# A change to a kernel

A Trainium2 kernel in raw Bass. Each change is traced through the code before it is run; then its result is given, and at the end why.

## The inputs

From the reference program:

~~~python
D_MODEL = 1024
BATCH = 1
SEQ = 256
DEPTH = 2
DEC_BATCH = 8
DEC_SEQ = 8
PAST_LEN = 2048
PAGE_SIZE = 128
POOL_GROUPS = 4
POOL_GROUP_DIM = 128
POOL_WIDTH = POOL_GROUPS * POOL_GROUP_DIM
POOL_WINDOWS = (2, 4, 8, 16)
POOL_BUF = max(POOL_WINDOWS) - 1
POOL_OUT_GROUP = D_MODEL // POOL_GROUPS
CONV_WIDTH = 512
CONV_KERNEL = 31
CONV_BUF = CONV_KERNEL - 1
DN_HEADS = 4
DN_DK = 128
DN_DV = 128
DN_QK = DN_HEADS * DN_DK
DN_V = DN_HEADS * DN_DV
QKV_WIDTH = 2 * DN_QK + DN_V
SHORT_KERNEL = 4
SHORT_BUF = SHORT_KERNEL - 1
CHUNK = 64
N_BRANCH = 3
POOL_OFF = 0
CONV_A_OFF = POOL_OFF + POOL_WIDTH
CONV_B_OFF = CONV_A_OFF + CONV_WIDTH
QKV_OFF = CONV_B_OFF + CONV_WIDTH
Z_OFF = QKV_OFF + QKV_WIDTH
DNA_OFF = Z_OFF + DN_V
DNB_OFF = DNA_OFF + DN_HEADS
GATE_OFF = DNB_OFF + DN_HEADS
IN_COLS = GATE_OFF + N_BRANCH * D_MODEL
D_FF = 2816
N_EXPERTS = 8
TOP_K = 2
D_FF_EXPERT = 1408
N_DENSE = (DEPTH + 1) // 2
N_MOE = DEPTH // 2
DEEPNORM_ALPHA = (2 * DEPTH) ** 0.25
~~~

The reference program's inputs, by name, type and shape:

~~~text
x_prompt: float32 [1, 256, 1024]
x_sample: float32 [8, 8, 1024]
state_pool: float32 [2, 8, 15, 512]
state_conv: float32 [2, 8, 30, 512]
state_qkv_conv: float32 [2, 8, 3, 1536]
state_delta: float32 [2, 8, 4, 128, 128]
w_in: float32 [2, 1024, 6664]
w_pool: float32 [2, 4, 128, 256]
pool_scale: float32 [2, 1024]
w_dw: float32 [2, 31, 512]
b_dw: float32 [2, 512]
conv_ln_g: float32 [2, 512]
conv_ln_b: float32 [2, 512]
w_conv_out: float32 [2, 512, 1024]
w_short: float32 [2, 4, 1536]
a_log: float32 [2, 4]
dt_bias: float32 [2, 4]
dn_norm_g: float32 [2, 128]
w_dn_out: float32 [2, 512, 1024]
w_out: float32 [2, 1024, 1024]
ln1_g: float32 [2, 1024]
ln1_b: float32 [2, 1024]
ffn_wg: float32 [1, 1024, 2816]
ffn_wu: float32 [1, 1024, 2816]
ffn_wd: float32 [1, 2816, 1024]
w_router: float32 [1, 1024, 8]
b_router: float32 [1, 8]
moe_wg: float32 [1, 8, 1024, 1408]
moe_wu: float32 [1, 8, 1024, 1408]
moe_wd: float32 [1, 8, 1408, 1024]
ln2_g: float32 [2, 1024]
ln2_b: float32 [2, 1024]
~~~

## The kernel

This version passes the check below. Parts that the changes do not touch are left out, as marked.

~~~python
import numpy as np
DEPTH, D, SEQ, NSEQ, TS = 2, 1024, 256, 8, 8
T = SEQ + NSEQ * TS
KT = D // 128
H = 4
CK, SK_, PB = 31, 4, 15
CB, SB = CK - 1, SK_ - 1
FT = 11
NE = 8
CAP = 128
ALPHA = (2 * DEPTH) ** 0.25
# ... lines 12 to 18 stand in the diff
U_AB = N_QKV
U_POOL = U_AB + N_AB
U_Z = U_POOL + N_POOL
U_G = U_Z + N_Z
# ... lines 23 to 28 left out
NOUT = 6 + 1 + H
# ... lines 30 to 52 left out
def build(nc, io):
# ... lines 54 to 59 left out
    with ctx:
# ... lines 61 to 87 left out
        (G, EXT) = lay(TOP, ("G", [128, 24, T], f32))
        (cxp, cxs, pxp, pxs, E1) = lay(EXT, ("cxp", [128, H, CB + SEQ], f32), ("cxs", [128, H, NSEQ, CB + TS], f32),
                                       ("pxp", [128, H, PB + SEQ], f32), ("pxs", [128, H, NSEQ, PB + TS], f32))
        (Ss, E2) = lay(EXT, ("Ss", [128, H, NSEQ, 128], f32))
        (qxp, qxs, qh, qT, kT, vT, Z, S, oT, tp, ts, TEMP) = lay(
            max(E1, E2), ("qxp", [128, 2, SB + SEQ], f32), ("qxs", [128, 2, NSEQ, SB + TS], f32),
            ("qh", [128, 12, NSEQ, SB], f32),
            ("qT", [128, H, T], f32), ("kT", [128, H, T], f32), ("vT", [128, H, T], f32), ("Z", [128, H, T], f32),
            ("S", [128, H, 128], f32), ("oT", [128, H, T], f32),
            ("tp", [128, 12, SB], f32), ("ts", [128, 12, NSEQ, SB], f32))
        (NT, YY, vb, kb, eg, aT, decT, dif, cacc, XX, T1, NN, kd, yb, E3) = lay(
            TEMP, *[(n, [128, H, 128], f32) for n in ("NT", "YY", "vb", "kb", "eg", "aT", "decT")],
            ("dif", [128, H, T], f32),
            ("cacc", [128, H, T], f32), *[(n, [128, H, 128], f32) for n in ("XX", "T1", "NN", "kd")],
            ("yb", [128, 2, T], f32))
        gb, dec, uu, wT, vn, tt = XX, YY, XX, T1, NN, yb
        (vblk, _) = lay(E3 - size([1, 2, T]) - 4 * size([1, H, 128]), ("vblk", [64, NSEQ, 128], f32))
        (pw, _) = lay(max(E1, E2), ("pw", [128, 2, PB + SEQ], f32))
# ... lines 106 to 129 left out
        def sem(name):
            return ctx.enter_context(nc.semaphore(name))
        def C(name, rows=128):
            o, w = CON[name]
            return con[0:rows, o:o + w]
        def ones(rows=128, n=128):
# ... lines 136 to 141 left out
        def P(l, name, i=0):
            o, _ = PAR[name]
            return par[:, l, o + i:o + i + 1]
        def over(ap, n):
            return ap.unsqueeze(1).broadcast_to([ap.shape[0], n, ap.shape[1]])
        def along(ap, n):
            return ap.unsqueeze(2).broadcast_to([ap.shape[0], ap.shape[1], n])
        xa_in, xb_in, par_in, con_in, qh_in = sem("xa_in"), sem("xb_in"), sem("par_in"), sem("con_in"), sem("qh_in")
        state_in, ss_in, out_done = sem("state_in"), sem("ss_in"), sem("out_done")
        raw_in = [sem(f"raw_in{i}") for i in range(3)]
        w_hi, w_lo, unit_done = sem("w_hi"), sem("w_lo"), sem("unit_done")
        evict_act, evict_dve = sem("evict_act"), sem("evict_dve")
        hist_zero, vch, ach = sem("hist_zero"), sem("vch"), sem("ach")
        qc_done, qt_done, qs_done, sqr_done = sem("qc_done"), sem("qt_done"), sem("qs_done"), sem("sqr_done")
# ... lines 156 to 162 stand in the diff
        csig, csilu = sem("csig"), sem("csilu")
        split_hi, split_lo = sem("split_hi"), sem("split_lo")
# ... lines 165 to 171 stand in the diff
        f_hi, f_lo, f_done = sem("f_hi"), sem("f_lo"), sem("f_done")
        f_silu, f_uev, f_dev, f_h = sem("f_silu"), sem("f_uev"), sem("f_dev"), sem("f_h")
        f_hhi, f_hlo, acc_init = sem("f_hhi"), sem("f_hlo"), sem("acc_init")
        rt_done, rt_top, rt_exp, gx_made, gb_done, gb_copied = (
            sem("rt_done"), sem("rt_top"), sem("rt_exp"), sem("gx_made"), sem("gb_done"), sem("gb_copied"))
        xsum, asum, fsum, acc_summed = sem("xsum"), sem("asum"), sem("fsum"), sem("acc_summed")
        ab_made, ab_moved, rt_made, rt_moved = sem("ab_made"), sem("ab_moved"), sem("rt_made"), sem("rt_moved")
        pos_done, flag_made, gate_made = sem("pos_done"), sem("flag_made"), sem("gate_made")
        xt_mm, xt_act, xt_dve = sem("xt_mm"), sem("xt_act"), sem("xt_dve")
        m_raw = [sem(f"m_raw{i}") for i in range(MRAW)]
        m_hi, m_lop, m_lod, m_done = sem("m_hi"), sem("m_lop"), sem("m_lod"), sem("m_done")
        m_p, m_pt, m_ptc, m_gs = sem("m_p"), sem("m_pt"), sem("m_ptc"), sem("m_gs")
        m_g, m_xea, m_xev = sem("m_g"), sem("m_xea"), sem("m_xev")
        m_silu, m_h, m_t, m_thi, m_tlo = sem("m_silu"), sem("m_h"), sem("m_t"), sem("m_thi"), sem("m_tlo")
        m_yhi, m_ylo, m_sc, m_acc = sem("m_yhi"), sem("m_ylo"), sem("m_sc"), sem("m_acc")
        acc_ready = sem("acc_ready")
        block = ctx.enter_context(nc.Block())
        def rows(t):
            return 128 if t < 2 else 64
# ... lines 191 to 196 left out
        def evicted(l, g):
            k = GROUPS[g]
            return (evict_act if k == "act" else evict_dve), l * GROUPS.count(k) + GROUPS[:g + 1].count(k)
# ... lines 200 to 205 left out
        def products(t):
            n = [[(f"n{i}", "dve")] if t == 0 else [] for i in range(8)]
            out = n[4] + n[5] + [("gc", "act"), ("R", "dve")] + n[6] + n[7] + [("kt", "dve"), ("vt", "dve"), ("G", "dve"), ("NT", "act")]
            if t == 2:
                out = out[:4] + [("cm", "dve")] + out[4:] + [("cv", "act")]
            top = 5 if t < 2 else 2
            for s in range(1, top + 1):
                out += [(f"t{s}", "dve")] + (n[0] if s == 1 else n[3] if s == 2 else [])
                out += ([(f"x{s}", "dve")] if s < top else []) + (n[1] if s == 1 else [])
                out += [(f"y{s}", "dve")] + (n[2] if s == 1 else [])
                out += [("A", "dve")] if s == 2 else []
            if t < 2:
                out += [("u", "act"), ("w", "act")]
                for c in range(2):
                    out += [(f"p{c}", "dve"), (f"o{c}", "act"), (f"s{c}", "dve")]
            else:
                out += [("u", "act"), ("w", "act"), ("p", "dve"), ("v", "act"), ("o", "dve")]
                out += [("rs", "act")] + [(f"b{h}", "dve") for h in range(H)]
                out += [(f"s{h}{b}", "dve") for h in range(H) for b in range(2)]
            return out
# ... lines 226 to 232 left out
        def read(l, t, name):
            return consumed(number(l, t, name))
# ... lines 235 to 244 left out
        def shifts(l, w):
            return 16 * l + 8 * (w - 1)
        def router_next(l, w):
            return (l, w) == (DEPTH - 1, 1)
# ... lines 249 to 257 stand in the diff
            return FUNIT if i < MG + MU else D
        def pooled(n):
            return n % MN in MPOOL
        def m_rest(n):
# ... lines 262 to 269 left out
        STEPS = []
        def whole(u):
            return [("part", (u, p)) for p in range(4)] + [("unit", u)]
        for u in range(N_QKV):
            quarters = whole(u)
            STEPS += quarters[:2] + ([("ssq", u - 3)] if 3 <= u < 11 else []) + quarters[2:3]
            STEPS += ([("ab", 1)] if u == 5 else []) + quarters[3:]
            STEPS += ([("qact", u - 1)] if u else []) + [("qconv", u)]
            STEPS += [("ab", 0)] if u == 3 else []
            STEPS += [("root", 0)] if u == 10 else []
        fill = []
        for u in range(U_AB, U_YD - 2):
            if u == U_YP:
                fill += [("dsplit", 0), ("gap", 0), ("gap", 0)]
            if u == U_YC:
                fill += [("csplit", 0), ("gap", 0)]
            fill += whole(u)
            if U_AB <= u < U_POOL and (u - U_AB) % 2:
# ... lines 288 to 298 stand in the diff
        def weight(t, n):
            return WEIGHT.get(n[0], 1.0) * (LATE if t == 2 else 1.0)
        def ready(s):
            if s[0] == "pool":
                return ("unit", U_POOL + s[1][0]) in STEPS
            return s[1][1] > 0 or ("glu", s[1][0]) in STEPS
# ... lines 305 to 311 stand in the diff
                STEPS += [("cnorm", ("cv", "t1", "y1", "t2").index(n))]
            done += weight(t, n)
# ... lines 314 to 320 stand in the diff
        STEPS += [("osplit", H - 1)] + whole(U_YD - 1)
        for i in range(4):
            STEPS += whole(U_YD + i) + ([("mix", 2 * i - 2), ("mix", 2 * i - 1)] if i else [])
        STEPS += [("mix", 6), ("mix", 7)]
        for i in range(8):
            STEPS += ([("vblk", i // 2)] if i % 2 == 0 else []) + whole(U_WO + i) + [("delta", (2, f"s{i // 2}{i % 2}"))]
        STEPS += [("ln", 1)]
        @block.sync
        def _(sp):
            def load_block(l, b):
                n = l * NB + b
                if n >= 3:
                    m, c = divmod(n - 3, NB)
                    sp.wait_ge(w_lo, m * NU + min(2 * c + 2, NU))
                w = min(2, NU - 2 * b)
                sp.dma_start(raw[:, n % 3, 0:w, :], io["w_mix"][l, :, 2 * b:2 * b + w, :]).then_inc(raw_in[n % 3], 16)
            def load_experts(l):
                lo, hi = e_range(l)
                with sp.Fori(lo, hi) as e:
                    for i in range(FU):
                        sp.wait_ge(f_lo, e * FU + (i + 1))
                        k = KT if i < 2 * FT else FT
                        if l == 0:
                            o = i * UNIT if i < 2 * FT else 2 * FT * UNIT + (i - 2 * FT) * FUNIT
                            src = io["w_ffn"][bass.ds(e, 1), :, o:o + k * 128].rearrange("e p n -> p (e n)")
                            dst = fraw[:, i % 5, 0:k * 128]
                        else:
# ... lines 348 to 352 left out
                            src = w[:, o:o + k * n].rearrange("p (k n) -> p k n", n=n)[:, :, 128 * c:128 * c + 128]
                            dst = fraw[:, i % 5, 0:k * 128].rearrange("p (k n) -> p k n", n=128)
                        sp.dma_start(dst, src).then_inc(fraw_in[i % 5], 16)
            sp.dma_start(X[:, 0:4, :], io["x"][:, 0:4, :]).then_inc(xa_in, 16)
            for l in range(DEPTH):
                load_block(l, 0)
                if l == 0:
                    sp.dma_start(X[:, 4:8, :], io["x"][:, 4:8, :]).then_inc(xb_in, 16)
                    sp.dma_start(par[:, :, :], io["par"]).then_inc(par_in, 16)
                else:
                    sp.wait_ge(split_lo, x_split(l))
                sp.dma_start(qh[:, :, :, :], io["st_qkv"][l]).then_inc(qh_in, 16)
                load_block(l, 1)
                if l == 0:
                    for dst, src in ((con[:, :], io["con"]), (wrt[:, :, :], io["w_router"]), (brt[:, :], io["b_router"])):
                        sp.dma_start(dst, src).then_inc(con_in, 16)
                for dst, src in ((wab[:, :, :], io["w_ab"][l]), (cxs[:, :, :, :], io["st_conv"][l]),
                                 (pxs[:, :, :, :], io["st_pool"][l])):
                    sp.dma_start(dst, src).then_inc(state_in, 16)
                for b in range(2, NB):
                    load_block(l, b)
                    if b == (U_G + 20) // 2:
                        sp.wait_ge(glu_done, 4 * (l + 1))
                        sp.wait_ge(*evicted(l, U_Z))
                        sp.wait_ge(tails_done, 12 * (l + 1))
                        for dst, src in ((io["o_conv_p"][l], cxp[:, :, SEQ:]), (io["o_conv_s"][l], cxs[:, :, :, :]),
                                         (io["o_pool_p"][l], pxp[:, :, SEQ:]), (io["o_pool_s"][l], pxs[:, :, :, :]),
                                         (io["o_qkv_p"][l], tp[:, :, :]), (io["o_qkv_s"][l], ts[:, :, :, :])):
# ... lines 381 to 387 stand in the diff
                sp.wait_ge(*read(l, 1, "s1"))
                sp.dma_start(io["o_delta_p"][l], S[:, :, :]).then_inc(out_done, 16)
                for h in range(H):
                    sp.wait_ge(*read(l, 2, f"s{h}1"))
                    sp.dma_start(io["o_delta_s"][l, :, h], Ss[:, h, :, :]).then_inc(out_done, 16)
                sp.wait_ge(out_done, (l + 1) * NOUT * 16)
                sp.wait_ge(split_lo, split(l, "m", 7))
                if l == 0:
                    load_experts(l)
                else:
                    for n in range(MT):
                        if n >= MRAW:
                            sp.wait_ge(*m_rest(n - MRAW))
# ... lines 401 to 404 left out
                    with sp.If(overflow(sp)):
                        sp.wait_ge(m_acc, 4 * NE)
                        load_experts(l)
            for m in range(0, KT, 2):
                sp.wait_ge(aff_done, shifts(DEPTH, 1) - KT + m + 2)
                sp.dma_start(io["y"][:, m:m + 2, :], X[:, m:m + 2, :]).then_inc(out_done, 16)
            sp.wait_ge(out_done, (NOUT * DEPTH + KT // 2) * 16)
        @block.gpsimd
        def _(pool):
# ... lines 414 to 428 left out
            def tap(l, i, k):
                if k == 0:
                    return
                n = tap_at(l, i, k)
                pool.wait_ge(tap_made, n)
                pool.wait_ge(tap_added, n - 1)
                pool.tensor_tensor(cacc[:, i, :], cacc[:, i, :], G[:, 20 + n % 4, :], ALU.add).then_inc(tap_added, 1)
# ... lines 436 to 468 left out
        def _(act):
            steps = [0]
            def link(ins):
                steps[0] += 1
                ins.then_inc(ach, 1)
                act.wait_ge(ach, steps[0])
# ... lines 475 to 524 left out
            def part(l, u, p):
# ... lines 526 to 538 left out
            def tap(l, i, k):
                n = tap_at(l, i, k)
                if k == 0:
                    act.wait_ge(glu_done, l * 4 + i + 1)
                elif n > 4:
                    act.wait_ge(tap_added, n - 4)
                w = P(l, "w_dw", CK * i + k)
                dst = cacc[:, i, :] if k == 0 else G[:, 20 + n % 4, :]
                kw = {"bias": P(l, "b_dw", i)} if k == 0 else {}
                f = ACT.Identity if k == 0 else ACT.Copy
                act.activation(dst[:, 0:SEQ], cxp[:, i, k:k + SEQ], f, scale=w, **kw)
                ins = act.activation(dst[:, SEQ:T].rearrange("p (b t) -> p b t", b=NSEQ), cxs[:, i, :, k:k + TS], f,
                                     scale=w, **kw)
                ins.then_inc(tap_made, 1)
                if k == 0:
                    act.wait_ge(tap_made, n)
                    if n > 1:
                        act.wait_ge(tap_added, n - 1)
                    act.sem_inc(tap_added, 1)
# ... lines 558 to 586 left out
            def ln(l, w):
                k, n0 = 8, ln_at(l, w)
                src = (None, X, acc)[w]
# ... lines 590 to 630 left out
            def dsplit(l):
                act.wait_ge(unit_done, l * NU + U_YP)
                for i in range(4):
                    act.wait_ge(d_made, l * 8 + 2 * i + 2)
                    act.activation(Xh[:, 4 + i, :], dif[:, i, :], ACT.Copy).then_inc(split_hi, 1)
            def csplit(l):
                for m in range(4):
                    act.wait_ge(csilu, l * 4 + m + 1)
                    act.activation(Xh[:, m, :], cacc[:, m, :], ACT.Copy, scale=0.5).then_inc(split_hi, 1)
            def delta(l, t, name):
# ... lines 641 to 643 left out
                if dict(products(t)).get(name) == "act" or name == "R":
                    act.wait_ge(dmm, j + 1)
                inc = consumed(j)[0]
                if name == "cm":
                    act.wait_ge(z_done, 4 * (l + 1))
                    for m in range(4):
# ... lines 650 to 652 left out
                        act.activation(sq[:, m % 2, :], cacc[:, m, :], ACT.Square).then_inc(ln_sq, 1)
                elif name == "cv":
                    act.activation(std[:, :], b[:, 0:T], ACT.Sqrt, scale=1.0 / 512, bias=1e-5).then_inc(inc, 1)
                elif name == "rs":
                    act.activation(std[0:8, :], b[0:8, 0:T], ACT.Sqrt, scale=1.0 / 128, bias=1e-6).then_inc(inc, 1)
                elif name == "gc":
                    act.activation(sc[0:r, 3:5, t, :], b[0:r, 0:8].rearrange("p (a h) -> p a h", a=2), ACT.Copy)
                    act.activation(sc[0:r, 5, t, :], b[0:r, 0:4], ACT.Exp)
                    act.activation(gs[:, :, :], b[:, 16:48].rearrange("p (h n) -> p h n", h=H), ACT.Exp).then_inc(inc, 1)
                    act.wait_ge(dif_made, l * 3 + t + 1)
                    act.activation(sc[0:r, 7, t, :], sc[0:r, 7, t, :], ACT.Exp).then_inc(kdec_made, 1)
                elif name == "R":
                    act.activation(eg[:, :, 0:r], b4, ACT.Exp).then_inc(eg_made, 1)
                    act.wait_ge(arg_made, l * 3 + t + 1)
                    act.activation(dec[0:r, :, 0:r], dec[0:r, :, 0:r], ACT.Exp, scale=-1.0)
                    act.activation(decT[0:r, :, 0:r], decT[0:r, :, 0:r], ACT.Exp).then_inc(dec_made, 1)
                elif name == "NT":
                    act.activation(NT[0:r, :, 0:r], b4[0:r], ACT.Copy).then_inc(inc, 1)
# ... lines 671 to 677 left out
                elif name == "v":
                    act.activation(vn[0:r, :, :], b[0:r, :].rearrange("p (h n) -> p h n", h=H), ACT.Copy).then_inc(inc, 1)
# ... lines 680 to 683 left out
                elif name == "o":
                    act.wait_ge(*read(l, 2, "o"))
                    act.wait_ge(*read(l, 1, "o1"))
# ... lines 687 to 702 left out
            def ffn(l):
                lo, hi = e_range(l)
# ... lines 705 to 851 left out
        def _(pe):
# ... lines 853 to 856 left out
            def part(l, u, p):
                n = l * NU + u
                g = FIRST[u]
                hi, lo = Wh[:, n % 3, :], Wl[:, n % 3, :]
# ... lines 861 to 932 left out
            def delta(l, t, name):
# ... lines 934 to 975 left out
                elif name in ("kt", "vt"):
                    if name == "kt":
                        pe.wait_ge(*read(l, 0, "n7"))
                        pe.wait_ge(qs_done, (l + 1) * 12)
                    src = kT if name == "kt" else vT
                    for h in heads:
                        ins = pe.transpose(out4(h, r, 128), src[:, h, cs], C("ident"))
                elif name == "G":
                    for h in heads:
                        ins = pe.matmul(out4(h, r, r), kT[:, h, cs], kT[:, h, cs], start=True, stop=True)
                elif name == "A":
                    pe.wait_ge(*read(l, 0, "n3"))
                    for h in heads:
                        ins = pe.matmul(out4(h, r, r), kT[:, h, cs], qT[:, h, cs], start=True, stop=True)
                elif name == "NT":
                    pe.wait_ge(*read(l, t, "G"))
                    for h in heads:
                        ins = pe.transpose(out4(h, r, r), NN[0:r, h, 0:r], C("ident", r)[:, 0:r])
# ... lines 994 to 1005 stand in the diff
                        ins = pe.matmul(out4(h, r, r), a[0:r, h, 0:r], c[0:r, h, 0:r], start=True, stop=True)
                elif name == "u":
                    pe.wait_ge(*read(l, t, "y5" if t < 2 else "y2"))
                    for h in heads:
# ... lines 1010 to 1016 left out
                elif name in ("p0", "p1"):
                    c = int(name[1])
                    pe.wait_ge(*read(l, t, "w"))
                    if (t, c) == (0, 0):
                        pe.wait_ge(s_zero, l + 1)
                    else:
                        pe.wait_ge(*(read(l, t, "s0") if c else read(l, t - 1, "s1")))
# ... lines 1024 to 1201 left out
            def ffn(l):
                lo, hi = e_range(l)
# ... lines 1204 to 1251 left out
        def _(dve):
            steps = [0]
            def step(ins):
                steps[0] += 1
                ins.then_inc(vch, 1)
                return steps[0]
            def link(ins):
                dve.wait_ge(vch, step(ins))
            def seqs(ap):
                return ap.rearrange("p (b t) -> p b t", b=NSEQ)
            def qconv(l, i):
# ... lines 1263 to 1265 left out
                last = {}
                for k in range(SK_):
                    w = P(l, "w_short", SK_ * i + k)
                    for part in (0, 1):
                        src = qxp[:, s, k:k + SEQ] if part == 0 else qxs[:, s, :, k:k + TS]
# ... lines 1271 to 1287 left out
            def glu(l, i):
                dve.wait_ge(*evicted(l, U_AB + 2 * i + 1))
                link(dve.scalar_tensor_tensor(out=cxp[:, i, CB:], in0=std[:, 0:SEQ], scalar=1.0, in1=cxp[:, i, CB:],
                                              op0=ALU.add, op1=ALU.mult))
                dve.scalar_tensor_tensor(out=cxs[:, i, :, CB:], in0=seqs(std[:, SEQ:T]), scalar=1.0,
                                         in1=cxs[:, i, :, CB:], op0=ALU.add, op1=ALU.mult).then_inc(glu_done, 1)
            def z_silu(l, i):
                dve.wait_ge(*evicted(l, U_Z + i))
                dve.scalar_tensor_tensor(out=Z[:, i, :], in0=sq[:, i % 2, :], scalar=1.0, in1=Z[:, i, :],
                                         op0=ALU.add, op1=ALU.mult).then_inc(z_done, 1)
            def ab_part(l):
                a = PAR["dt"][0]
                dve.wait_ge(ab_copied, l + 1)
                dve.tensor_tensor(tmp3[:, 0, :, :], ab[:, :, 0:4], over(par[:, l, a:a + 4], 3), ALU.add).then_inc(ab_dve, 1)
                dve.wait_ge(ab_act, 3 * l + 3)
                dve.wait_ge(ab_dve, 2 * l + 1)
                link(dve.scalar_tensor_tensor(out=tmp3[:, 1, :, :], in0=tmp3[:, 0, :, :], scalar=0.0, in1=tmp3[:, 1, :, :],
                                              op0=ALU.max, op1=ALU.add))
                link(dve.scalar_tensor_tensor(out=sc[:, 0, :, :], in0=tmp3[:, 1, :, :], scalar=-1.0,
                                              in1=over(tmp3[:, 2, 0, :], 3), op0=ALU.mult, op1=ALU.mult))
                link(dve.tensor_scalar(sc[:, 1, :, :], sc[:, 1, :, :], 0.5, 0.5, ALU.mult, ALU.add))
                dve.tensor_scalar(sc[:, 2, :, :], sc[:, 1, :, :], 0.5, None, ALU.mult).then_inc(ab_dve, 1)
# ... lines 1310 to 1357 stand in the diff
                if w == 2:
                    wrest((l + 1) * NU)
                    wrest((l + 1) * NU + 1)
                dve.wait_ge(ln_sum, 2 * l + w)
                for m in range(k):
                    if w == 1:
                        dve.wait_ge(*evicted(l, FIRST[U_WO + m]))
                    else:
                        dve.wait_ge(acc_ready, l + 1)
                    dve.scalar_tensor_tensor(out=src[:, m, :], in0=PS[6][:, 0:T], scalar=-1.0 / (128 * k), in1=src[:, m, :],
                                             op0=ALU.mult, op1=ALU.add).then_inc(ln_cent, 1)
# ... lines 1369 to 1375 left out
                def shifted(m):
                    dve.wait_ge(ln_norm, n0 + m + 1)
                    dve.tensor_scalar(X[:, m, :], X[:, m, :], P(l, bias, m), None, ALU.add).then_inc(aff_done, 1)
                def rest(m):
                    dve.wait_ge(split_hi, split(l, "x1" if w == 1 else "x2", m))
                    dve.scalar_tensor_tensor(out=Xl[:, m, :], in0=X[:, m, :], scalar=P(l, bias, m),
                                             in1=Xh[:, m, :].bitcast(f32), op0=ALU.add, op1=ALU.subtract).then_inc(split_lo, 1)
# ... lines 1383 to 1402 left out
            def cnorm(l, stage):
                n0 = ln_at(l, 0)
                if stage == 0:
                    dve.wait_ge(*read(l, 2, "cv"))
                    dve.wait_ge(ln_cent, n0 + 4)
                    link(dve.reciprocal(rstd[:, :], std[:, :]))
                    for m in range(4):
                        dve.tensor_tensor(cacc[:, m, :], cacc[:, m, :], rstd[:, :], ALU.mult).then_inc(ln_norm, 1)
                if stage == 3:
                    for m in range(4):
                        dve.wait_ge(csig, l * 4 + m + 1)
                        dve.scalar_tensor_tensor(out=cacc[:, m, :], in0=sq[:, m % 2, :], scalar=1.0, in1=cacc[:, m, :],
                                                 op0=ALU.add, op1=ALU.mult).then_inc(csilu, 1)
            def dsplit(l):
                for i in range(4):
                    dve.wait_ge(split_hi, split(l, "d", i))
                    dve.tensor_tensor(Xl[:, 4 + i, :], dif[:, i, :], Xh[:, 4 + i, :].bitcast(f32), ALU.subtract)\
                        .then_inc(split_lo, 1)
            def csplit(l):
                for m in range(4):
                    dve.wait_ge(split_hi, split(l, "c", m))
# ... lines 1424 to 1429 stand in the diff
                n4 = {"kt": 128, "vt": 128, "p0": 128, "p1": 128, "s0": 128, "s1": 128}.get(name, r)
# ... lines 1431 to 1437 stand in the diff
                def lev(s, n="lev"):
                    o = CON[n][0] + 128 * s
                    return over(con[0:r, o:o + r], H)
                if name[0] == "n":
# ... lines 1442 to 1446 left out
                elif name == "rs":
                    dve.wait_ge(*read(l, t, "rs"))
                    dve.reciprocal(rstd[0:8, :], std[0:8, :]).then_inc(rms_inv, 1)
                elif name[0] == "b":
                    h = int(name[1])
                    dve.wait_ge(*read(l, 2, "o"))
                    dve.scalar_tensor_tensor(out=oT[:, h, :], in0=oT[:, h, :], scalar=P(l, "dn_g"), in1=b[:, 0:T],
                                             op0=ALU.mult, op1=ALU.mult).then_inc(inc, 1)
                elif name == "cm":
                    for m in range(4):
                        dve.wait_ge(*conved(l, m))
                        ins = dve.scalar_tensor_tensor(out=cacc[:, m, :], in0=b[:, 0:T], scalar=-1.0 / 512,
                                                       in1=cacc[:, m, :], op0=ALU.mult, op1=ALU.add)
                        if m < 3:
                            ins.then_inc(ln_cent, 1)
                    link(ins)
# ... lines 1463 to 1470 stand in the diff
                elif name == "R":
                    dve.wait_ge(eg_made, l * 3 + t + 1)
                    link(dve.tensor_tensor(decT[0:r, :, 0:r], b4[0:r], along(scal(3), r), ALU.subtract))
                    dve.tensor_scalar(dec[0:r, :, 0:r], decT[0:r, :, 0:r], 0.0, None, ALU.max).then_inc(inc, 1)
                    dve.tensor_scalar(decT[0:r, :, 0:r], decT[0:r, :, 0:r], 0.0, None, ALU.min).then_inc(arg_made, 1)
                elif name == "kt":
                    dve.wait_ge(kdec_made, l * 3 + t + 1)
                    dve.tensor_tensor(kb[0:r, :, :], b4[0:r], along(scal(6), 128), ALU.mult)
# ... lines 1479 to 1511 stand in the diff
                elif name in ("p0", "p1"):
# ... lines 1513 to 1518 stand in the diff
                        ins = dve.scalar_tensor_tensor(out=S[:, h, :], in0=S[:, h, :], scalar=gs[:, h, c:c + 1],
                                                       in1=b4[:, h, :], op0=ALU.mult, op1=ALU.add)
                    ins.then_inc(inc, 1)
                    dve.wait_ge(*read(l, t, name))
                elif name == "p":
                    dve.wait_ge(*read(l, t, "u"))
                    both = b[:, :].rearrange("p (h i a n) -> p h i a n", h=H, i=NSEQ, a=2)
                    at = [a.rearrange("p h (i n) -> p h i n", i=NSEQ) for a in (uu[:, :, 0:r], oT[:, :, cols(t)])]
                    dve.tensor_copy(at[1], both[:, :, :, 1, :])
                    dve.tensor_tensor(at[0], at[0], both[:, :, :, 0, :], ALU.subtract).then_inc(inc, 1)
                elif name == "o":
                    dve.wait_ge(*read(l, t, "p"))
                    dve.tensor_tensor(oT[:, :, cols(t)], oT[:, :, cols(t)], b4, ALU.add).then_inc(inc, 1)
                elif name == "v":
                    dve.wait_ge(*read(l, t, "v"))
# ... lines 1534 to 1538 left out
            def vblk_of(l, h):
                dve.wait_ge(dmm, number(l, 2, f"s{h}0"))
# ... lines 1541 to 1559 left out
            def part(l, u, p):
# ... lines 1561 to 1598 left out
            def ffn(l):
                lo, hi = e_range(l)
# ... lines 1601 to 1666 left out
            def experts(l):
# ... lines 1668 to 1692 left out
                def add(pair, m):
# ... lines 1694 to 1743 left out
            for m in range(KT):
                dve.wait_ge(split_hi, m + 1)
                dve.tensor_tensor(Xl[:, m, :], X[:, m, :], Xh[:, m, :].bitcast(f32), ALU.subtract).then_inc(split_lo, 1)
# ... lines 1747 to 1749 left out
            for l in range(DEPTH):
                for kind, x in STEPS:
# ... lines 1752 to 1760 left out
                        glu(l, x)
                    elif (kind, x) == ("ab", 1):
                        ab_part(l)
                    elif kind == "root":
# ... lines 1765 to 1772 stand in the diff
                        dsplit(l)
                    elif kind == "csplit":
                        csplit(l)
                    elif kind == "ln":
# ... lines 1777 to 1808 left out
def _constants():
# ... lines 1810 to 1824 left out
    lev = [((i >> (s + 1)) == (j >> (s + 1))) & ((i >> s) & 1 == 1) & ((j >> s) & 1 == 0) for s in range(6)]
# ... lines 1826 to 1830 left out
    put("before", np.tile((np.arange(NE)[None, :] < np.arange(NE)[:, None]).astype(np.float32).ravel(), (128, 1)))
# ... lines 1832 to 1834 left out
def kernel(**inputs):
# ... lines 1836 to 1867 left out
        for name, v in (("w_dw", _tiles(a["w_dw"][l]).transpose(0, 2, 1)), ("b_dw", _tiles(a["b_dw"][l])),
                        ("cg", _tiles(a["conv_ln_g"][l])), ("cb", _tiles(a["conv_ln_b"][l])),
                        ("w_short", _tiles(a["w_short"][l]).transpose(0, 2, 1)), ("pscale", _tiles(a["pool_scale"][l])),
                        ("dn_g", _tiles(a["dn_norm_g"][l])), ("ln1_g", _tiles(a["ln1_g"][l])), ("ln1_b", _tiles(a["ln1_b"][l])),
                        ("ln2_g", _tiles(a["ln2_g"][l])), ("ln2_b", _tiles(a["ln2_b"][l])),
                        ("a_log", np.tile(a["a_log"][l], (128, 1))), ("dt", np.tile(a["dt_bias"][l], (128, 1)))):
# ... lines 1874 to 1894 left out
    io = {k: nc.dram_tensor(k, v.shape, mybir.dt.from_np(v.dtype), kind="ExternalInput").ap() for k, v in arrays.items()}
    io |= {k: nc.dram_tensor(k, s, mybir.dt.float32, kind="ExternalOutput").ap() for k, s in outs.items()}
# ... lines 1897 to 1908 left out
~~~

## The check

Each version is built for the chip and then run in the instruction-level simulator with its race detector on. The run must end, and the outputs must be finite and agree with the reference within bounds. A version can fail by a data race, a semaphore race, a deadlock, NaN or inf, wrong values, a read of memory that it has not written, or a refusal by the build. The simulator fills memory that was never written with NaN and refuses most reads of bytes that still belong to an earlier tile.

## Change 1, to the kernel above

~~~diff
--- before.py
+++ after.py
@@ -12,7 +12,6 @@
 CHUNK = 64
 WINDOWS = (2, 4, 8, 16)
 GATE_OFF = 3592
-PTAP = 2
 UNIT = 1024
 FUNIT = FT * 128
 N_QKV, N_AB, N_POOL, N_Z, N_G, N_YP, N_YC, N_YD, N_WO = 12, 8, 4, 4, 24, 1, 4, 4, 8
@@ -156,7 +155,7 @@
         ssq_done, nrm_root, nrm_inv = sem("ssq_done"), sem("nrm_root"), sem("nrm_inv")
         tails_done = sem("tails_done")
         ab_done, ab_copied, ab_act, ab_dve = sem("ab_done"), sem("ab_copied"), sem("ab_act"), sem("ab_dve")
-        glu_done, conv_dve, tap_made, tap_added, z_done, d_made = sem("glu_done"), sem("conv_dve"), sem("tap_made"), sem("tap_added"), sem("z_done"), sem("d_made")
+        glu_done, tap_made, tap_added, z_done, d_made = sem("glu_done"), sem("tap_made"), sem("tap_added"), sem("z_done"), sem("d_made")
         ln_sum, ln_cent, ln_sq, ln_sqs = sem("ln_sum"), sem("ln_cent"), sem("ln_sq"), sem("ln_sqs")
         ln_std, ln_norm, aff_done, caff_done = sem("ln_std"), sem("ln_norm"), sem("aff_done"), sem("caff_done")
         yp_seen = sem("yp_seen")
@@ -165,7 +164,7 @@
         yp_done, mix_done = sem("yp_done"), sem("mix_done")
         dmm, d_act, d_dve = sem("dmm"), sem("d_act"), sem("d_dve")
         gb_made, dif_made, kdec_made, eg_made = sem("gb_made"), sem("dif_made"), sem("kdec_made"), sem("eg_made")
-        arg_made, dec_made, xy0_made = sem("arg_made"), sem("dec_made"), sem("xy0_made")
+        arg_made, dec_made, x0_made, y0_made = sem("arg_made"), sem("dec_made"), sem("x0_made"), sem("y0_made")
         s_zero, rms_sq, rms_sum, rms_inv, o_made = sem("s_zero"), sem("rms_sq"), sem("rms_sum"), sem("rms_inv"), sem("o_made")
         vblk_made = sem("vblk_made")
         fraw_in = [sem(f"fraw_in{i}") for i in range(5)]
@@ -249,9 +248,9 @@
         def sqs_at(l, w):
             return ln_at(l, w) - l - (w > 0)
         def conved(l, i):
-            return (conv_dve, l * PTAP + i + 1) if i < PTAP else (tap_added, tap_at(l, i, CK - 1))
+            return tap_added, tap_at(l, i, CK - 1)
         def tap_at(l, i, k):
-            return (l * (4 - PTAP) + i - PTAP) * CK + k + 1
+            return (4 * l + i) * CK + k + 1
         def e_range(l):
             return (0, 2) if l == 0 else (2, 2 + NE)
         def mwidth(i):
@@ -288,11 +287,10 @@
                 fill += [("glu", (u - U_AB) // 2)]
         STEPS += [("qact", 11)] + fill[:8]
         fill = fill[8:]
-        taps = [("tap", (i, k)) for i in range(PTAP) for k in range(CK)]
-        for i in range(4):
-            at = (2 * i + 3) * len(taps) // 11
-            taps[at:at] = [("pool", (i, 1)), ("pool", (i, 0))]
-        ptaps = [("ptap", (i, k)) for i in range(PTAP, 4) for k in range(CK)]
+        def pool_ops(i, part):
+            return WINDOWS[i].bit_length() + (2 if part == 0 else 0)
+        pools = [("pool", (i, part, s)) for i in range(4) for part in (1, 0) for s in range(pool_ops(i, part))]
+        ptaps = [("ptap", (i, k)) for i in range(4) for k in range(CK)]
         LATE = 1.14
         WEIGHT = {"t": 1.93, "x": 0.08, "y": 1.51, "u": 0.88, "w": 0.72, "p": 0.42,
                   "k": 1.18, "v": 1.42, "A": 0.07, "n": 0.38, "s": 1.08}
@@ -305,7 +303,7 @@
         CHAIN = [(t, n) for t, n, _ in PROD if n != "rs" and not (t == 2 and n[0] in "bs")]
         total, done = sum(weight(t, n) for t, n in CHAIN), 0.0
         early = sum(weight(t, n) for t, n in CHAIN if t < 2)
-        queues = [(fill, len(fill), 0.0, total), (taps, len(taps), 5.0, early), (ptaps, len(ptaps), 6, early)]
+        queues = [(fill, len(fill), 0.0, total), (pools, len(pools), 14.0, early), (ptaps, len(ptaps), 5, early)]
         for t, n in CHAIN:
             STEPS += [("delta", (t, n))]
             if t == 2 and n in ("cv", "t1", "y1", "t2"):
@@ -314,7 +312,8 @@
             for todo, count, lo, hi in queues:
                 while todo and count - len(todo) < count * (done - lo) / (hi - lo) and (todo is fill or ready(todo[0])):
                     STEPS += [todo.pop(0)]
-        assert not fill and not taps and not ptaps
+        assert not fill and not pools and not ptaps
+        assert STEPS.index(("pool", (3, 0, 5))) < STEPS.index(("dsplit", 0))
         STEPS += [("delta", (2, "rs"))] + whole(U_YD - 2)
         for i in range(H):
             STEPS += [("delta", (2, f"b{i}")), ("rms", i)] + ([("osplit", i - 1)] if i else [])
@@ -381,7 +380,6 @@
                             sp.dma_start(dst, src).then_inc(out_done, 16)
                     if b == (U_YP + 2) // 2:
                         sp.wait_ge(d_made, 8 * (l + 1))
-                        sp.wait_ge(*conved(l, PTAP - 1))
                         sp.wait_ge(*conved(l, 3))
                         sp.wait_ge(out_done, (l * NOUT + 6) * 16)
                         sp.dma_start(Ss[:, :, :, :], io["st_delta"][l]).then_inc(ss_in, 16)
@@ -994,12 +992,15 @@
                 elif name[0] == "t" :
                     s = int(name[1])
                     if s == 1:
-                        pe.wait_ge(xy0_made, l * 3 + t + 1)
+                        pe.wait_ge(x0_made, l * 3 + t + 1)
+                        pe.wait_ge(*read(l, t, "NT"))
                     else:
                         pe.wait_ge(*read(l, t, f"x{s - 1}"))
                     for h in heads:
                         ins = pe.matmul(out4(h, r, r), NT[0:r, h, 0:r], XX[0:r, h, 0:r], start=True, stop=True)
                 elif name[0] in "xy":
+                    if name[1] == "1":
+                        pe.wait_ge(y0_made, l * 3 + t + 1)
                     pe.wait_ge(*read(l, t, "t" + name[1]))
                     for h in heads:
                         a, c = (YY, T1) if name[0] == "x" else (T1, YY)
@@ -1310,48 +1311,38 @@
             def root(l):
                 dve.wait_ge(nrm_root, l + 1)
                 dve.reciprocal(rstd[0:8, :], std[0:8, :]).then_inc(nrm_inv, 1)
-            def pool(l, i, part):
-                w = WINDOWS[i]
-                dve.wait_ge(*evicted(l, U_POOL + i))
-                d = dif[:, i, :]
+            summed = [0]
+            def pool(l, i, part, s):
+                w, n = WINDOWS[i], PB + (SEQ if part == 0 else TS)
+                d, levels = dif[:, i, :], WINDOWS[i].bit_length() - 1
                 src = pxp[:, i, :] if part == 0 else pxs[:, i, :, :]
-                n = PB + (SEQ if part == 0 else TS)
                 def at(ap, a, b):
                     return ap[:, a:b] if part == 0 else ap[:, :, a:b]
                 bufs = [pw[:, q, :] if part == 0 else pw[:, q, 0:NSEQ * n].rearrange("p (b t) -> p b t", b=NSEQ)
                         for q in (0, 1)]
-                cur, step_, q = src, 1, 0
-                while step_ < w:
-                    lo = 2 * step_ - 1
-                    link(dve.tensor_tensor(at(bufs[q], lo, n), at(cur, lo, n), at(cur, lo - step_, n - step_), ALU.add))
-                    cur, step_, q = bufs[q], 2 * step_, 1 - q
-                out = d[:, 0:SEQ] if part == 0 else seqs(d[:, SEQ:T])
-                ins = dve.scalar_tensor_tensor(out=out, in0=at(cur, PB, n), scalar=1.0 / w, in1=at(src, PB, n),
-                                               op0=ALU.mult, op1=ALU.subtract)
-                if part == 0:
-                    link(ins)
+                whole_sum, spare = bufs[(levels - 1) % 2], pw[:, levels % 2, 0:16]
+                if s == 0:
+                    dve.wait_ge(*evicted(l, U_POOL + i))
+                    if l or i or part == 0:
+                        dve.wait_ge(d_made, l * 8 + 2 * i + (part == 0))
+                else:
+                    dve.wait_ge(vch, summed[0])
+                if s < levels:
+                    lo, cur = 2 ** (s + 1) - 1, bufs[(s - 1) % 2] if s else src
+                    ins = dve.tensor_tensor(at(bufs[s % 2], lo, n), at(cur, lo, n), at(cur, lo - 2 ** s, n - 2 ** s), ALU.add)
+                elif s == levels:
+                    out = d[:, 0:SEQ] if part == 0 else seqs(d[:, SEQ:T])
+                    ins = dve.scalar_tensor_tensor(out=out, in0=at(whole_sum, PB, n), scalar=1.0 / w, in1=at(src, PB, n),
+                                                   op0=ALU.mult, op1=ALU.subtract)
+                elif s == levels + 1:
                     o = CON["invcnt"][0] + 16 * i
-                    link(dve.tensor_tensor(pw[:, q, 0:16], cur[:, PB:PB + 16], con[:, o:o + 16], ALU.mult))
-                    ins = dve.tensor_tensor(d[:, 0:16], pw[:, q, 0:16], src[:, PB:PB + 16], ALU.subtract)
-                ins.then_inc(d_made, 1)
-                dve.wait_ge(d_made, l * 8 + 2 * i + (2 if part == 0 else 1))
-            last = {}
-            def tap(l, i, k):
-                w = P(l, "w_dw", CK * i + k)
-                for part in (0, 1):
-                    src = cxp[:, i, k:k + SEQ] if part == 0 else cxs[:, i, :, k:k + TS]
-                    out = cacc[:, i, 0:SEQ] if part == 0 else seqs(cacc[:, i, SEQ:T])
-                    if k == 0:
-                        if part == 0:
-                            dve.wait_ge(glu_done, l * 4 + i + 1)
-                        ins = dve.tensor_scalar(out, src, w, P(l, "b_dw", i), ALU.mult, ALU.add)
-                    else:
-                        dve.wait_ge(vch, last[part])
-                        ins = dve.scalar_tensor_tensor(out=out, in0=src, scalar=w, in1=out, op0=ALU.mult, op1=ALU.add)
-                    if k == CK - 1 and part:
-                        ins.then_inc(conv_dve, 1)
-                    else:
-                        last[part] = step(ins)
+                    ins = dve.tensor_tensor(spare, whole_sum[:, PB:PB + 16], con[:, o:o + 16], ALU.mult)
+                else:
+                    ins = dve.tensor_tensor(d[:, 0:16], spare, src[:, PB:PB + 16], ALU.subtract)
+                if s == pool_ops(i, part) - 1:
+                    ins.then_inc(d_made, 1)
+                else:
+                    summed[0] = step(ins)
             def ln(l, w):
                 k, n0 = 8, ln_at(l, w)
                 src = (None, X, acc)[w]
@@ -1424,6 +1415,12 @@
                     dve.scalar_tensor_tensor(out=Xl[:, m, :], in0=cacc[:, m, :], scalar=0.5,
                                              in1=Xh[:, m, :].bitcast(f32), op0=ALU.mult, op1=ALU.subtract)\
                         .then_inc(split_lo, 1)
+            def decays_along(l, t):
+                r = rows(t)
+                dve.wait_ge(ab_dve, 2 * l + 2)
+                if t:
+                    dve.wait_ge(*read(l, t - 1, "p1"))
+                dve.tensor_copy(gb[0:r, :, :], along(sc[0:r, 0, t, :], 128)).then_inc(gb_made, 1)
             def delta(l, t, name):
                 j, r = number(l, t, name), rows(t)
                 b = dbank(j)
@@ -1431,7 +1428,7 @@
                 b4 = b[:, 0:4 * n4].rearrange("p (h n) -> p h n", h=H)
                 p = "s" if t == 2 else "p"
                 inc = consumed(j)[0]
-                if dict(products(t))[name] == "dve":
+                if dict(products(t))[name] == "dve" and name != "A":
                     dve.wait_ge(dmm, j + 1)
                 def scal(i):
                     return sc[0:r, i, t, :]
@@ -1463,8 +1460,8 @@
                     dve.sem_inc(ln_cent, 1)
                     dve.sem_inc(inc, 1)
                 elif name == "gc":
-                    dve.wait_ge(ab_dve, 2 * l + 2)
-                    dve.tensor_copy(gb[0:r, :, :], along(scal(0), 128)).then_inc(gb_made, 1)
+                    if t == 0:
+                        decays_along(l, 0)
                     dve.wait_ge(*read(l, t, "gc"))
                     dve.tensor_tensor(scal(7), scal(4), scal(3), ALU.subtract).then_inc(dif_made, 1)
                     link(dve.tensor_tensor(scal(6), scal(1), scal(5), ALU.mult))
@@ -1479,33 +1476,35 @@
                     dve.tensor_tensor(kd[0:r, :, :], b4[0:r], along(scal(7), 128), ALU.mult).then_inc(inc, 1)
                 elif name == "vt":
                     dve.tensor_tensor(vb[0:r, :, :], b4[0:r], along(scal(2), 128), ALU.mult).then_inc(inc, 1)
-                elif name == "G":
                     dve.wait_ge(dec_made, l * 3 + t + 1)
                     link(dve.scalar_tensor_tensor(out=dec[0:r, :, 0:r], in0=dec[0:r, :, 0:r], scalar=-1.0,
                                                   in1=over(C("strict_" + p, r), H), op0=ALU.mult, op1=ALU.mult))
                     link(dve.tensor_tensor(dec[0:r, :, 0:r], dec[0:r, :, 0:r], along(scal(1), r), ALU.mult))
+                elif name == "G":
                     dve.tensor_tensor(NN[0:r, :, 0:r], b4[0:r], dec[0:r, :, 0:r], ALU.mult).then_inc(inc, 1)
+                    dve.wait_ge(*read(l, t, "G"))
+                    link(dve.tensor_tensor(XX[0:r, :, 0:r], NN[0:r, :, 0:r], lev(0), ALU.mult))
+                    dve.tensor_tensor(XX[0:r, :, 0:r], XX[0:r, :, 0:r], over(C("ident", r)[:, 0:r], H), ALU.add)\
+                        .then_inc(x0_made, 1)
                 elif name == "A":
                     link(dve.tensor_tensor(decT[0:r, :, 0:r], decT[0:r, :, 0:r], over(C("cum_" + p, r), H), ALU.mult))
                     dve.wait_ge(*read(l, 0, "n3"))
                     dst = eg[:, :, :] if t < 2 else wT[:, :, 64:128]
                     dve.tensor_tensor(dst, qT[:, :, cols(t)], eg[:, :, 0:r], ALU.mult)
+                    dve.wait_ge(dmm, j + 1)
                     dve.tensor_tensor(aT[0:r, :, 0:r], b4[0:r], decT[0:r, :, 0:r], ALU.mult).then_inc(inc, 1)
                 elif name == "NT":
-                    dve.wait_ge(*read(l, t, "G"))
-                    link(dve.tensor_tensor(XX[0:r, :, 0:r], NN[0:r, :, 0:r], lev(0), ALU.mult))
-                    link(dve.tensor_tensor(XX[0:r, :, 0:r], XX[0:r, :, 0:r], over(C("ident", r)[:, 0:r], H), ALU.add))
                     dve.wait_ge(*read(l, t, "NT"))
                     link(dve.tensor_tensor(YY[0:r, :, 0:r], NT[0:r, :, 0:r], lev(0, "lev0t"), ALU.mult))
                     dve.tensor_tensor(YY[0:r, :, 0:r], YY[0:r, :, 0:r], over(C("ident", r)[:, 0:r], H), ALU.add)\
-                        .then_inc(xy0_made, 1)
+                        .then_inc(y0_made, 1)
                 elif name[0] == "t":
                     dve.tensor_tensor(T1[0:r, :, 0:r], b4[0:r], lev(int(name[1])), ALU.mult).then_inc(inc, 1)
                 elif name[0] in "xy":
                     m = XX if name[0] == "x" else YY
                     s = int(name[1])
                     if s == 1:
-                        dve.wait_ge(xy0_made, l * 3 + t + 1)
+                        dve.wait_ge(x0_made if name[0] == "x" else y0_made, l * 3 + t + 1)
                     elif name[0] == "y":
                         dve.wait_ge(*read(l, t, f"y{s - 1}"))
                     dve.tensor_tensor(m[0:r, :, 0:r], m[0:r, :, 0:r], b4[0:r], ALU.add).then_inc(inc, 1)
@@ -1513,6 +1512,8 @@
                     q = slice(64 * int(name[1]), 64 * int(name[1]) + 64)
                     dve.wait_ge(*read(l, t, "u"))
                     dve.tensor_tensor(vn[q, :, :], uu[q, :, :], b4[q], ALU.subtract).then_inc(inc, 1)
+                elif name == "o1":
+                    decays_along(l, t + 1)
                 elif name in ("s0", "s1"):
                     c = int(name[1])
                     for h in range(H):
@@ -1765,8 +1766,6 @@
                         root(l)
                     elif kind == "pool":
                         pool(l, *x)
-                    elif kind == "tap":
-                        tap(l, *x)
                     elif kind == "cnorm":
                         cnorm(l, x)
                     elif kind == "dsplit":
~~~

### Trace

1. Hunks in order.
- `PTAP` is removed.
- `conv_dve` is removed. `xy0_made` is split into `x0_made` and `y0_made`.
- `conved` and `tap_at` now number four channel groups on `tap_added`.
- `STEPS`: pool work is cut into single instructions, `taps` is gone, and `ptaps` covers i = 0..3. Queue bounds change and a new assert appears.
- Sync drops one `conved` wait before the `Ss` load.
- PE: `t1` waits for `x0_made` and the NT eviction. `x1` and `y1` wait for `y0_made`.
- DVE: `pool` is rewritten (`pw`, `dif`, `d_made`, `vch`) and `tap` is removed.
- DVE delta: `decays_along` writes `gb` at `o1`; the `dec` scaling moves to `vt`; X0 moves to `G`; `A` waits on `dmm` later.

2. Tap numbers. `(4 * l + i) * CK + k + 1` gives (0,0,0) = 1, (0,1,0) = 32, (0,3,30) = 124, (1,0,0) = 125 and (1,3,30) = 248. There are no gaps. At n = 1, ACT skips the `tap_added` wait and increments it to 1. GpSimd at n = 2 waits `tap_made` 2 and `tap_added` 1. At n = 32, ACT waits `tap_made` 32 and `tap_added` 31 before its `sem_inc`, so GpSimd's increment to 31 is ordered ahead of it, and GpSimd at 33 waits for 32. Every increment of the two-engine semaphore is chained.

3. Tap scratch `G[:, 20 + n % 4, :]`. n = 2, 3, 4 use slots 22, 23, 20 without a wait. n = 5 uses slot 21 after `tap_added` 1. n = 6 reuses slot 22 after 2. At n = 126 ACT waits for 122. Do layer 0's gates in slots 20..23 still have readers then? ACT's k = 0 waits for layer 1's `glu_done`, which DVE raises after layer 0's `mix` steps. ACT's k = 1 follows in order. Closed. The layer's last tap ends at the same queue bound, `early`, as before; the eviction wait for gate unit 20 is in omitted lines.

4. `cacc` groups 0 and 1 now come from ACT and GpSimd. The readers: `cm` does `dve.wait_ge(*conved(l, m))`, at 31, 62, 93 and 124 in layer 0. Sync waits `conved(l, 3)` = 124 before loading `Ss` over `cxp`. ACT reads `cxp` before `tap_made`, GpSimd adds after it, and `tap_added` 124 comes after all earlier adds. The dropped wait is implied.

5. Pool counts. `bit_length` of 2, 4, 8, 16 is 2, 3, 4, 5. Part 1 has 2, 3, 4, 5 instructions and part 0 has 4, 5, 6, 7, so 36 in all. For w = 16 the levels are 4: s = 0..3 are sums, 4 is the mean difference, 5 is the `invcnt` product and 6 writes `d[:, 0:16]` and raises `d_made`. The assert names s = 5, not s = 6. Could s = 6 land after `("dsplit", 0)`? DVE's `dsplit` waits for `split_hi`, ACT's for `d_made` 8, and that would be a deadlock. The positions have to be worked out.

6. Weights of a t < 2 block without the n products: gc, R, kt, vt, G, NT = 6.6; t 9.65; x 0.32; y 7.55; A 0.07; u, w 1.6; p 0.84; o 2; s 2.16; sum 30.79. The n products add 3.04 at t = 0, so `early` = 64.62. The t = 2 chain is about 20.07 * 1.14 = 22.9, so `total` is about 87.5. The last pool item is released when `done` > 14 + 50.62 * 35 / 36 = 63.2. After t = 1's `s1`, `done` is 64.62, so it is released there. `dsplit` stands behind units 12..51, 200 entries plus extras less 8, in a queue of roughly 220. It is released near 0.9 of `total`, close to 79. s = 6 precedes it by a wide margin, and the loose assert does no harm. Readiness: `U_POOL + 3` is about 60 entries in, near `done` 24, ahead of its pool turn. Groups of `ptaps` need `glu`, the last about 44 entries in; the fourth group starts near 50. Both queues empty.

7. Pool data. At s = 1, `bufs[0]` is read and `bufs[1]` written with lo = 3 and offset 2, as the old loop did. Part 1 needs 8 * 23 = 184 columns of 271. For w = 2, `whole_sum` is buffer 0 and `spare` buffer 1. For w = 16, they are 1 and 0. Each s > 0 waits `vch` >= `summed[0]`, its direct predecessor in the chain, even with other DVE work between. The first sum of the next part waits `d_made` at 8l + 2i (part 1) or 8l + 2i + 1 (part 0), so `pw` is not overwritten under its last reader. `spare` was last read by the final sum, whose successor s = levels was already waited. The final subtraction waits for the product and thereby for the earlier write of `d`.

8. `pw` lies over `qxp`. Are its readers done at (0, 1, 0), which has no `d_made` wait for l = 0? `qconv` is DVE work, and gc, R and vt links wait the full `vch` count before `done` reaches 14. Its ending lines are omitted, but the links of `glu` and delta stand between. No hazard shown.

9. `gb` is `XX`, also `uu`. The early write at `o1` of t = 0 and 1 must follow the reads of `uu` in p0 and p1. `dve.wait_ge(*read(l, t - 1, "p1"))` inside `decays_along(l, t + 1)` names exactly block t's p1, and d_dve's count includes p0. PE's matmuls for `o1` and `s1` use `vn` = `NN`, not `XX`. `gb_made` still rises once per block, three per layer. `ab_dve` is waited at 2l + 2. With t + 1 = 2, r is 64. The dispatch line for `o1` on DVE is omitted; ACT-owned `gc` and `NT` already have DVE branches, so delta is called for such names.

10. X0 now writes `XX` in `G`. PE's reads of `gb`, in `gc` and `R`, ended before the `dmm` count of `R`, waited on DVE. `NN` is waited by `read(l, t, "G")`. Does `NN` overwrite `vn` in use by PE? The previous block's `s1` was awaited through `dmm`, and `o1` precedes it on PE. Closed.

11. `dec` is `YY`. The scaling in `vt` follows `dec_made`, which ACT raises after `arg_made`, incremented in DVE's earlier `R`. There is no cycle. `G` reads `dec` after two links. Y0 overwrites `YY` in `NT`, after `read(l, t, "G")`.

12. PE `t1` reads `NT` and `XX`, both waited. `x1` reads `YY` and `T1`: `y0_made`, then `read t1`. DVE's x1 adds into `XX` only after `dmm` of x1, past PE's t1 read, and waits `x0_made`. y1 waits `y0_made` and its own `dmm`, past x1's read of `YY`. PE's x2 reads `YY` after t2's DVE count, which includes y1.

13. `A` multiplies into `eg` before `dmm`. The last PE reader of `eg` is the previous block's `o1`, finished before ACT's `eg` write. PE's `A` reads only `kT` and `qT`; `qT` is finished by `n3`. At t = 2 the target `wT[:, :, 64:128]` is disjoint from `T1[0:64, :, 0:64]`, and t = 1's p0 and p1 reads of `wT` were awaited. `b4` is read only after `dve.wait_ge(dmm, j + 1)`. The Trainium skill warns that a DVE read after write needs a semaphore; `link` on `decT` provides it.

14. Weighing. Counts, chains and aliases hold. The riskiest new access is the early `gb` write over `uu`, closed by the wait on block t's p1. The near miss is the assert on s = 5, closed by the positions in step 6. The residue is in omitted lines: gate evictions into slots 20..23 and DVE dispatch. The forecast is a pass.

Verdict before the run: it passes the check (chance of passing: 88 in 100).

### Result

The version failed with a data race.

~~~text
RaceCondition: Single-core race (core 0)
WRITE(gs_65) without proper synchronization with prior op READ(gs_65) which is DVE instruction #229, but this WRITE is only synchronized with DVE instructions through #227.
Prior Instruction I-16333 : DVE TensorScalarPtr wait:S[dmm]>=37 out=[dt.float32@S_85_set:[[512, 128], [1, 128]]] in=[dt.float32@S_85_set:[[512, 128], [1, 128]], dt.float32@gs_65_set+1:[[32, 128], [1, 1]], dt.float32@ps4_set:[[512, 128], [1, 128]]] op0=AluOpType.mult reverse0=False op1=AluOpType.add reverse1=False apply_transpose=False is_tensor_scalar_addr=False is_scalar_tensor_tensor=True is_tensor_tensor_scan=False negate_second_output=False 
Current Instruction I-3032 : ACT Activation out=[dt.float32@gs_65_set:[[32, 128], [1, 32]]] in=[dt.float32@ps5_set+16:[[512, 128], [1, 32]], 0, 1, 0] func=ActivationFunctionType.Exp  update:S[d_act]++1
~~~

## Trying a fix

The current line is ACT's `gc` Exp writing `gs`. The prior line is a DVE state update reading `gs` at offset 1, head 0 with c = 1, waiting `dmm` 37. Block 0 of layer 0 has 8 + 6 + 15 + 2 + 6 = 37 products, so this is its `s1`, and the writer is block 1's `gc`. ACT waits only for PE's product, which likely waits for `gb_made`. Before the change DVE raised `gb_made` inside block 1's `gc`, after `s1`. The added `decays_along(l, t + 1)` at `o1` raises it before `s1`, so it no longer covers those reads; DVE #227 is likely that copy. ACT must wait for `s1` of block t - 1. Waiting directly before the `gs` write keeps the early `gb` copy; block 2 needs the same wait.

~~~diff
--- before.py
+++ after.py
@@ -657,4 +657,6 @@
                     act.activation(sc[0:r, 3:5, t, :], b[0:r, 0:8].rearrange("p (a h) -> p a h", a=2), ACT.Copy)
                     act.activation(sc[0:r, 5, t, :], b[0:r, 0:4], ACT.Exp)
+                    if t:
+                        act.wait_ge(*read(l, t - 1, "s1"))
                     act.activation(gs[:, :, :], b[:, 16:48].rearrange("p (h n) -> p h n", h=H), ACT.Exp).then_inc(inc, 1)
                     act.wait_ge(dif_made, l * 3 + t + 1)
~~~

DVE's `s1` count is raised by its last head's update, after all `gs` reads of `s0` and `s1`, so both later blocks are covered. Block 0 still gets its order from `decays_along(l, 0)` in `gc`. No cycle is expected: `s1` needs only earlier work, and the old order held ACT's write behind it too. No count or space changes. The remaining risk is another order that the late `gb_made` supplied in omitted lines, or an unrelated fault later in the run. Chance of passing: 85 in 100.

The patched version passed the check.

The run confirms that the wait orders ACT's `gs` write after `s1`, and that nothing else in the simulated run fails; the patched version was not run on a chip. The patch cures the fault. It keeps the early `gb` copy and gives up only the overlap of the later blocks' `gs` Exp, and of ACT work behind it, with the previous `s1`. That ACT waits only for PE's product is partly a guess at left-out lines.

## Why change 1 failed

Engines run independently, and only semaphores order them; the Trainium skill's architecture page says so, and the race message shows it. Until the change, the place of the `gb` copy behind `s1` on DVE ordered the old `gs` reads too, through PE's next `gc` product; that PE waits for `gb_made` there is inferred, since those lines are left out. A chip could be harmed: if DVE lags, `S` is scaled with the next block's decay (not run).

The trace in hindsight. Step 9 went wrong. It tested the early copy only for its own bytes ("The early write at `o1` of t = 0 and 1 must follow the reads of `uu` in p0 and p1") and counted `gb_made`. It assumed that the signal carried nothing else. The printed code showed otherwise: `s0` and `s1` read `scalar=gs[:, h, c:c + 1]`, and ACT's `gc` rewrites `gs[:, :, :]`. Listing the `delta` work on DVE between the new and old places of the copy gives `s1`; the other work there comes from the `fill` and `pools` queues. Step 14 then named that write as riskiest and closed it with the p1 wait, which does not cover `s1`, so its claim that the chains hold and its forecast of a pass were wrong.

Step 6 has a small slip: `done` is 63.54 after t = 1's `o1`, already past 63.2, so the last pool item is released there and not after `s1`. Its conclusion about `dsplit` is unaffected. Step 7 says that `spare` was last read by the final sum. For w = 2 the one sum reads `src` and writes buffer 0, while `spare` is buffer 1, which no earlier pool part of that layer used; the step's order still holds.

To carry over. When an instruction that raises a semaphore is moved earlier on its engine, list every instruction it now precedes and check whether another engine overwrites what those read or write, or reads what they write, on the strength of that signal alone, directly or through a third engine.
